# A change to a kernel

A Trainium2 kernel in raw Bass. Each change is traced through the code before it is run; then its result is given, and at the end why.

## The inputs

From the reference program:

~~~python
D_MODEL = 1024
BATCH = 1
SEQ = 256
DEPTH = 2
CHUNK = 64
Q_BLOCK = 128
N_A_LAYERS = DEPTH // 2
N_B_LAYERS = DEPTH - N_A_LAYERS
SSM_GROUP = 16
SSM_GROUPS = D_MODEL // SSM_GROUP
SSM_STATE = 64
DT_MIN = 0.001
DT_MAX = 0.1
N_HEADS = 16
QK_NOPE_DIM = 64
QK_ROPE_DIM = 32
V_HEAD_DIM = 64
Q_LORA_RANK = 256
KV_LORA_RANK = 256
ROPE_THETA = 10000.0
ATTN_SCALE = 1.0 / math.sqrt(QK_NOPE_DIM + QK_ROPE_DIM)
D_FF = ((8 * D_MODEL + 3 * 256 - 1) // (3 * 256)) * 256
EPS = 1e-6
DEPTH_2 = 1
N_META = 16
BLOCK_Q = 128
META_PAD = BLOCK_Q - N_META
ATTN_HEADS = 8
HEAD_DIM = 64
ATTN_WIDTH = ATTN_HEADS * HEAD_DIM
CONV_GROUPS = 8
CONV_WIDTH = 512
CONV_K = 3
D_FF_2 = 2816
NORM_EPS = 1e-6
IN_SPLITS = (ATTN_WIDTH, ATTN_WIDTH, ATTN_WIDTH, ATTN_HEADS,
             CONV_WIDTH, CONV_WIDTH, CONV_WIDTH, D_MODEL, D_MODEL)
IN_COLS = ATTN_WIDTH * 3 + ATTN_HEADS + CONV_WIDTH * 3 + D_MODEL * 2
_drawn_inputs = setup_inputs
def setup_inputs(seed=0):
    out = dict(first_inputs(seed))
    for name, value in second_inputs(seed + 1).items():
        if name != "x":
            out[name + "_2"] = value
    return out
def setup_inputs(seed=0):
    import zlib
    import numpy as np
    out = dict(_drawn_inputs(seed))
    spreads = {}
    factors = {'norm1_g': 8.0,
     'norm2_g': 4.294,
     's5_lam_re': 200.0,
     's5_log_dt': 2.708,
     's5_b_re': 3.537,
     's5_b_im': 3.44,
     's5_c_re': 3.438,
     's5_c_im': 3.49,
     's5_b_glu': 8.0,
     'kv_ada_b': 6.524,
     'kv_norm_g': 8.0,
     'kv_a_norm_g': 8.0,
     'k_nope_norm_g': 8.0,
     'k_rope_norm_g': 8.0,
     'mla_q_norm_g': 8.0,
     'mla_q_nope_norm_g': 8.0,
     'mla_q_rope_norm_g': 8.0,
     'b_forget_2': 95.088,
     'g_ffn2_post_2': 16.714,
     'meta_tokens_2': 6.545,
     'g_ffn1_pre_2': 8.0,
     'g_ffn1_post_2': 8.0,
     'g_mix_pre_2': 4.634,
     'g_mix_post_2': 7.512,
     'g_ffn2_pre_2': 3.071}
    for name, (base, spread) in spreads.items():
        noise = np.random.default_rng([zlib.crc32(name.encode()), seed]).standard_normal(out[name].shape)
        drawn = base * np.exp(spread * noise) if base else spread * noise
        out[name] = __import__('jax').numpy.asarray(drawn.astype(out[name].dtype))
    for name, factor in factors.items():
        out[name] = (out[name] * factor).astype(out[name].dtype)
    return out
~~~

## The kernel

This version passes the check below. Parts that the changes do not touch are left out, as marked.

~~~python
import math
import numpy as np
import concourse.bass as bass
from concourse import mybir
from contextlib import ExitStack
D = 1024
SEQ = 256
NMETA = 16
TALL = SEQ + NMETA
F = 2816
P = 128
KT = D // P
# ... lines 13 to 91 left out
def build(nc, A, out):
    fp32, i32, f32r = mybir.dt.float32, mybir.dt.int32, mybir.dt.float32r
    ALU, ACT, AX = mybir.AluOpType, mybir.ActivationFunctionType, mybir.AxisListType
    MUL, ADD, SUB = ALU.mult, ALU.add, ALU.subtract
    ctx = ExitStack()
    with ctx:
# ... lines 98 to 102 left out
        SQ = sb("SQ", [P, KT, TALL])
# ... lines 104 to 106 left out
        MOD = sb("MOD", [P, 112])
        GS = sb("GS", [P, 5, KT])
# ... lines 109 to 111 left out
        SG = sb("SG", [P, 2, 2, TALL])
# ... lines 113 to 115 left out
        SMALL = sb("SMALL", [P, 64])
# ... lines 117 to 119 left out
        HH = sb("HH", [P, KT, TALL], f32r)
# ... lines 121 to 125 left out
        PARTS = sb("PARTS", [P, ARENA_F], f32r)
        PS = ctx.enter_context(nc.psum_tensor("PS", [P, 8, 512], fp32))
# ... lines 128 to 143 left out
        HL, at = arena(at, KT, TALL, area=PARTS)
# ... lines 145 to 222 left out
        GB = SMALL[:, 40:48].rearrange("p (a b) -> p a b", a=2)
# ... lines 224 to 262 left out
        AT = {}
# ... lines 264 to 272 left out
        FFN = {}
# ... lines 274 to 319 left out
        names = """unit_done rope_used v_proj uq_packed kv_packed const_loaded x_loaded meta_loaded vrow_zero vrow_loaded c_loaded s5_loaded b_loaded cm_loaded pos_loaded bf_loaded
            tr_ready tr_used lam_ready lam_used bt_ready bt_used ct_ready ct_used cact_ready late_loaded cexp_ready lrow_dve lrow_act
            b_pow c_pow ct_exp bd_exp k_ready k_used r_ready kw_laid s_done gelu_read ada_sum
            z_ready meta_used row_copied ada_cols turn_sin turn_cos xt_ready res_ready norm_sq norm_sum norm_stat norm_std norm_scaled h_ready
            ada_used bu_ready prod_ready v_ready y_ready gelu_ready sig_ready
            silu_ready hid_ready kv_sq kv_stat kv_std kv_norm kr_rot kr_done hp_proj hp_sq hp_stat hp_ln hp_raw hp_std hp_scaled hp_rot hp_done
            v_copied hk_scaled hk_ready s_ready smax_ready exp_ready prob_ready pt_ready pt_copied o_ready o_copied
            rope_sin rope_ang meta_ready qk_copied v2_copied f_act meta_sum f_ready fb_ready fq_ready fb_copied fq_copied
            ada_acc ada_turn gelu_hi w_hi w_lo norm_hi hid_hi hid_lo o_hi post_scaled rope_cos mix_sum mix_hi conv_raw conv_hi o2_hi s2_ready s2_sb s2_max s2_exp s2_prob pt2_ready pt2_copied o2_ready o2_copied
            c_copied u_ready conv_ready gate_ready mix_ready mix_part out_copied stored
            gate_scaled up_read shift_hi rc_ready rc_copied f_scaled gat_scaled yg_ready xo_ready xo_copied yo_ready row_std
            dve_step act_step pool_step""".split()
        ada_loaded = [sem(f"ada_loaded{h}") for h in range(3)]
        S = {n: sem(n) for n in names}
        R_INIT, R_GLU, R_FFN0, R_WO, R_FFN1, R_Y2, R_X2, R_YM, R_XM, R_Y3, R_X3 = range(11)
        NORM_IN = [R_INIT, R_GLU, R_FFN0, R_WO, R_FFN1, R_Y2, R_X2, R_YM, R_XM, R_Y3]
        STAT_BANK = [5, 4, 0, 7, 7, 0, 7, 4, 7, 4]
        N_TOK = [SEQ] * 4 + [TALL] * 3 + [SEQ] * 3
        FFN_TOK = [SEQ, SEQ, TALL, SEQ]
        FFNS = ["ffn0", "ffn1", "ffn2", "ffn3"]
        FFN_H = [1, 3, 4, 6]
        FFN_OUT = [R_FFN0, R_FFN1, R_Y2, R_Y3]
# ... lines 342 to 357 stand in the diff
            n = 2 * (s - ADA_LAST)
            return AT["ada_gap"] + n if n < 4 else AT["ada_late"] + n - 4
        KEYS = ((NMETA, P), (NMETA + P, P), (0, NMETA))
        def x_of(n):
            if n in (5, 7, 9):
                return YB[:, :, 0:N_TOK[n]]
# ... lines 364 to 369 left out
        T_COARSE, T_FINE = (v.unsqueeze(1).broadcast_to([P, PAIRS, 8]) for v in
# ... lines 371 to 375 left out
        def _(sp):
# ... lines 377 to 384 left out
            while u < len(UNITS):
# ... lines 386 to 392 left out
                gate, g0, up, up0, down = FFN[kts]
                gate, up, down = (w.rearrange("p k (n c) -> p k n c", c=256) for w in (gate, up, down))
# ... lines 395 to 417 left out
        def _(pool):
# ... lines 419 to 435 left out
            for name, n in HEAD_GAINS:
# ... lines 437 to 439 left out
                pool.dma_start(VROW[at:at + 1, 1, 0:n * c].rearrange("p (n c) -> p n c", n=n),
                             src.unsqueeze(1).broadcast_to([1, n, c])).then_inc(S["vrow_loaded"], 16)
# ... lines 442 to 450 left out
            for n in range(2 * len(ADA_FFN0 + ADA_FFN1)):
# ... lines 452 to 455 left out
                if n >= 3:
                    pool.wait_ge(S["ada_sum"], n - 2)
                pool.dma_start(ADW[:, n % 3, :, :], w[:, 4 * h:4 * h + 4, at * 512:(at + 1) * 512]).then_inc(ada_loaded[n % 3], 16)
        @block.scalar
        def _(act):
            steps = [0]
            def link(ins):
                steps[0] += 1
                ins.then_inc(S["act_step"], 1)
                act.wait_ge(S["act_step"], steps[0])
            def squares(n, label=None):
                x, T = x_of(n), N_TOK[n]
                for m in range(KT):
                    if label is not None and m == KT - 2:
                        w_highs(label, 0, 1)
                    if n in (1, 2, 5, 7) and m == KT - 2:
                        nc.scalar.preload_act_table_set("natural_log_exp_and_others")
                    act.wait_ge(S["res_ready"], KT * NORM_IN[n] + m + 1)
                    nc.scalar.activation(SQ[:, m, 0:T], x[:, m, :], ACT.Square).then_inc(S["norm_sq"], 1)
# ... lines 475 to 481 left out
            def gained(n, gains, m0, m1):
                x, T = x_of(n), N_TOK[n]
                for m in range(m0, m1):
                    act.wait_ge(S["res_ready"], KT * NORM_IN[n] + m + 1)
                    nc.scalar.activation(HH[:, m, 0:T], x[:, m, :], ACT.Copy, scale=gains[:, m:m + 1]).then_inc(S["norm_hi"], 1)
            def squared(n, m0, m1):
                x, T = x_of(n), N_TOK[n]
                for m in range(m0, m1):
                    act.wait_ge(S["res_ready"], KT * NORM_IN[n] + m + 1)
                    nc.scalar.activation(SQ[:, m, 0:T], x[:, m, :], ACT.Square).then_inc(S["norm_sq"], 1)
            def gains(name):
                return VEC[:, VAT[name]:VAT[name] + KT]
            def shift(n, col):
                for m in range(KT):
                    act.wait_ge(S["norm_scaled"], KT * SCALED[n] + m + 1)
                    nc.scalar.activation(H[:, m, 0:SEQ], H[:, m, 0:SEQ], ACT.Identity,
                                         bias=MOD[:, col + m:col + m + 1]).then_inc(S["h_ready"], 1)
            def high(n, col=None):
                T = N_TOK[n]
                for m in range(KT):
                    act.wait_ge(S["norm_scaled"], KT * SCALED[n] + m + 1)
                    if col is None:
                        ins = nc.scalar.copy(HH[:, m, 0:T], SQ[:, m, 0:T])
                    else:
                        ins = nc.scalar.activation(HH[:, m, 0:T], SQ[:, m, 0:T], ACT.Identity,
                                                   bias=MOD[:, col + m:col + m + 1])
                    ins.then_inc(S["norm_hi"], 1)
            def w_high(u, i=None, at=None):
                n = 16 * (u // SLOTS + 1)
                act.wait_ge(w_loaded[u % SLOTS], n if i is None else i * 16 + n)
                w = width(u if at is None else at)
                nc.scalar.copy(WH[:, u % SLOTS, 0:w], RING[:, u % SLOTS, 0:w]).then_inc(S["w_hi"], 1)
            def w_highs(label, *which):
                for n in which:
                    w_high(AT[label] + n)
# ... lines 517 to 534 stand in the diff
                    nc.scalar.copy(HIDHP[:, j, :, 0:T], SG[:, p, :, 0:T]).then_inc(S["hid_hi"], 1)
                    w_high(u0 + 2 * q + 5, i)
                if f == 0:
                    for j in range(MT):
                        pair(j, j % 2, j)
                    for d in range(4, 16):
                        w_high(u0 + 2 * MT + d)
# ... lines 542 to 547 left out
                for j in range(8, MT):
                    pair(j, j % 2, j)
                for d in range(4, 16):
                    w_high(u0 + 2 * MT + d)
                    if f == 1 and d in (6, 10, 14):
                        m = (d - 6) // 2
                        gained(4, gains("g_ffn1_pre_2"), m, m + 2)
                        squared(4, m, m + 2)
                    if f == 3 and d == 10:
                        for b in range(4):
                            act.wait_ge(S["xo_ready"], b + 1)
                            nc.scalar.copy(OUTT[:, b // 2, (b % 2) * 512:(b % 2) * 512 + 512], PS[:, b, :]).then_inc(S["xo_copied"], 1)
# ... lines 560 to 567 left out
            nc.scalar.activation(LROW[0:PAIRS, 2, :].rearrange("p (g n) -> p g n", g=2),
                                 LROW[0:PAIRS, 3, 0:2].unsqueeze(2).broadcast_to([PAIRS, 2, NST]), ACT.Exp).then_inc(S["lrow_act"], 1)
            act.dma_start(SG[0:NMETA, :, :, :].rearrange("p a b c -> p (a b c)")[:, 0:D], A["meta_tokens_2"]).then_inc(S["meta_loaded"], 16)
# ... lines 571 to 573 left out
            for b in range(2):
                act.wait_ge(S["xt_ready"], b + 1)
                nc.scalar.copy(X[:, 2 * b:2 * b + 2, NMETA:], PS[:, b, :].rearrange("p (m t) -> p m t", m=2)).then_inc(S["res_ready"], 2)
            act.wait_ge(S["lrow_dve"], 2)
            nc.scalar.activation(LT[:, 13, :], LT[:, 6, :], ACT.Sin).then_inc(S["lrow_act"], 1)
            nc.scalar.activation(LT[:, 14, :], LT[:, 7, :], ACT.Sin, scale=-1.0, bias=hpi).then_inc(S["lrow_act"], 1)
            act.dma_start(BF[:, :], A["b_forget_2"].rearrange("a h -> h a")).then_inc(S["bf_loaded"], 16)
            for b in range(2, 4):
                act.wait_ge(S["xt_ready"], b + 1)
                nc.scalar.copy(X[:, 2 * b:2 * b + 2, NMETA:], PS[:, b, :].rearrange("p (m t) -> p m t", m=2)).then_inc(S["res_ready"], 2)
# ... lines 584 to 587 left out
            nc.scalar.activation(HOT[:, :, 5], PS[:, 4, 0:KT], ACT.Silu).then_inc(S["cexp_ready"], 1)
            half = [CN[:, C_HALF + g:C_HALF + g + 1] for g in range(2)]
            def row_copy(s):
# ... lines 591 to 593 left out
                nc.scalar.copy(ROWS[:, s % 2, :], PS[:, 4 if s < ADA_FRONT else 7, :]).then_inc(S["row_copied"], 1)
            def rows_copy():
                act.wait_ge(S["unit_done"], ada_unit(ADA_FRONT - 1) + 2)
                nc.scalar.copy(ROWS[:, 0, :], PS[:, 4, :]).then_inc(S["row_copied"], ADA_FRONT - ADA_FIRST)
            def meta_copy():
                act.wait_ge(S["meta_ready"], 1)
                nc.scalar.copy(X[:, :, 0:NMETA], PS[:, 6, 0:KT * NMETA].rearrange("p (m t) -> p m t", m=KT)).then_inc(S["meta_used"], 1)
# ... lines 601 to 628 left out
            def bt_out(k):
                for i in range(2):
                    act.wait_ge(S["bt_ready"], 2 * k + i + 1)
                    src = PS[:, 2 * i:2 * i + 2, :].rearrange("p b (k n) -> p (b k) n", n=P)
                    nc.scalar.copy(BT4[k][i], src).then_inc(S["bt_used"], 1)
# ... lines 634 to 641 left out
            def gelu(kt):
                act.wait_ge(S["y_ready"], kt + 1)
                nc.scalar.activation(SQ[:, kt, 0:SEQ], PS[:, 5 + kt % 2, 0:SEQ], ACT.Gelu_apprx_tanh).then_inc(S["gelu_read"], 1)
                act.wait_ge(S["gelu_read"], kt + 1)
                nc.scalar.copy(HH[:, kt, 0:SEQ], SQ[:, kt, 0:SEQ]).then_inc(S["gelu_hi"], 1)
# ... lines 647 to 662 left out
            act.wait_ge(S["ada_used"], 1)
# ... lines 664 to 666 left out
            nc.scalar.activation(by_pair(COS), by_pair(COS), ACT.Sin, scale=-TWO_PI, bias=hpi).then_inc(S["turn_sin"], 1)
# ... lines 668 to 670 left out
            nc.scalar.activation(RMUL[:, :, 1:], R4[:, 0, :].unsqueeze(2).broadcast_to([P, PAIRS, NCH - 1]), ACT.Copy)
            nc.scalar.activation(RMUL[:, :, 0:1], R4[:, 0, :].unsqueeze(2), ACT.Copy, scale=0.0).then_inc(S["r_ready"], 1)
# ... lines 673 to 676 left out
            for kt in range(KT):
                gelu(kt)
                if kt in (1, 2):
                    w_highs("glu", kt - 1)
                if kt == 4:
                    rows_copy()
            w_highs("glu", 2, 3)
            for c in range(4):
                act.wait_ge(S["unit_done"], AT["glu"] + c + 1)
                if c >= 2:
                    act.wait_ge(S["res_ready"], KT * R_GLU + 2 * (c - 1))
                for half in range(2):
                    nc.scalar.activation(SG[:, c % 2, half, 0:SEQ], PS[:, 2 * (c % 2) + half, 0:SEQ], ACT.Sigmoid,
# ... lines 690 to 699 stand in the diff
            act.dma_start(POSI[:, :], A["positions"].broadcast_to([P, SEQ])).then_inc(S["pos_loaded"], 16)
            for m in range(KT):
                act.wait_ge(S["hk_scaled"], m + 1)
                nc.scalar.activation(HK[:, m, :], HK[:, m, :], ACT.Identity, bias=MOD[:, KV_SHIFT + m:KV_SHIFT + m + 1])\
                    .then_inc(S["hk_ready"], 1)
            shift(2, 48 + ADA_SHIFT1)
            act.wait_ge(S["rope_ang"], 1)
            nc.scalar.activation(SINQ[:, :], POSF[:, 0, :], ACT.Sin)
            nc.scalar.activation(COSQ[:, :], POSF[:, 1, :], ACT.Sin, scale=-1.0, bias=hpi)\
# ... lines 709 to 711 left out
            for b in range(3):
                rows = P if b < 2 else ROPE
                nc.scalar.activation(SQ[0:rows, b, 0:SEQ], PS[0:rows, b, 0:SEQ], ACT.Square).then_inc(S["kv_sq"], 1)
            act.wait_ge(S["unit_done"], AT["dq"] + 1)
            for b in range(3, 5):
                nc.scalar.activation(SQ[:, b, 0:SEQ], PS[:, b, 0:SEQ], ACT.Square).then_inc(S["kv_sq"], 1)
            act.wait_ge(S["kv_stat"], 1)
            nc.scalar.activation(STD[:, :], PS[:, 5, :], ACT.Ln, bias=eps)
# ... lines 720 to 724 left out
            for s in range(11):
# ... lines 726 to 730 left out
                if s >= 1:
# ... lines 732 to 735 left out
                    nc.scalar.activation(SDH[:, s1, :], PS[:, 2 + s1 % 2, :], ACT.Ln, bias=eps).then_inc(S["hp_ln"], 1)
# ... lines 737 to 740 left out
            for n in range(4):
# ... lines 742 to 745 left out
                nc.scalar.copy(VT[:, n % 2, n // 2 * 512:(n // 2 + 1) * 512], PS[:, V_BANK[n], :]).then_inc(S["v_copied"], 1)
            for h in range(HEADS1 + 4):
                if h < HEADS1:
# ... lines 749 to 753 left out
                    nc.scalar.activation(q, PS[:, bank, 0:P], ACT.Exp, bias=SMALL[:, b:b + 1], accum_out=SMALL[:, b + 2:b + 3])
                    nc.scalar.activation(k, PS[:, bank, P:3 * P], ACT.Exp, bias=SMALL[:, b + 1:b + 2], accum_out=SMALL[:, b + 3:b + 4])\
                        .then_inc(S["exp_ready"], 1)
                if 2 <= h <= HEADS1 + 1:
# ... lines 758 to 761 left out
                    nc.scalar.copy(PT1[:, g % 4, :], PS[:, 2 + g % 2, 0:3 * P]).then_inc(S["pt_copied"], 1)
                if h == 11:
                    act.wait_ge(S["unit_done"], AT["ada_late"] + 2 * ADA_LATE)
                    act.wait_ge(S["ada_cols"], ADA_LAST + 2)
                    nc.scalar.copy(ROWS[:, 0, :], PS[:, 7, :]).then_inc(S["row_copied"], 1)
                if h >= 5 and h % 2 == 1:
                    k = (h - 5) // 2
                    act.wait_ge(S["o_ready"], k + 1)
# ... lines 770 to 776 stand in the diff
                gained(3, GS[:, 3, :], 2 * c, 2 * c + 2)
                if c != 2:
                    w_highs("ffn1", c - c // 3)
                squared(3, 2 * c, 2 * c + 2)
            w_highs("ffn1", 3)
            std(3)
            silu_ffn(1)
            w_highs("ffn2", 0, 1)
            gained(4, gains("g_ffn1_pre_2"), 6, 8)
            w_highs("ffn2", 2)
            squared(4, 6, 8)
            w_highs("ffn2", 3)
            std(4)
            silu_ffn(2)
            squares(5, "q2")
            std(5)
            gained(6, gains("g_mix_pre_2"), 0, KT)
            w_highs("q2", 2)
            squared(6, 0, KT)
# ... lines 796 to 808 left out
            nc.scalar.activation(FROW[0:HEADS2, 3, :], FROW[0:HEADS2, 2, :], ACT.Ln, bias=one[0:HEADS2]).then_inc(S["f_act"], 1)
# ... lines 810 to 812 left out
            for i in range(11):
# ... lines 814 to 823 left out
                if 2 <= i <= HEADS2 + 1:
# ... lines 825 to 829 left out
                    nc.scalar.copy(PT2[0:NMETA, g % 2, 384:640], PS[0:NMETA, 3, 0:SEQ]).then_inc(S["pt2_copied"], 1)
                if i >= 4 and i % 2 == 0:
                    k = (i - 4) // 2
                    act.wait_ge(S["o2_ready"], 2 * k + 2)
                    nc.scalar.copy(O2H[:, k, :], PS[:, 4, 0:SEQ]).then_inc(S["o2_hi"], 1)
                if i == 4:
                    act.wait_ge(S["conv_raw"], 1)
                    nc.scalar.copy(CBH, SQ[:, 4:8, 0:SEQ]).then_inc(S["conv_hi"], 1)
# ... lines 838 to 842 left out
            for m in range(KT):
                act.wait_ge(S["mix_sum"], m + 1)
                nc.scalar.copy(HH[:, m, 0:SEQ], SQ[:, m, 0:SEQ]).then_inc(S["mix_hi"], 1)
# ... lines 846 to 860 left out
        def _(dve):
            steps = [0]
            def link(ins):
                steps[0] += 1
                ins.then_inc(S["dve_step"], 1)
                dve.wait_ge(S["dve_step"], steps[0])
            V = nc.vector
            def rstd(n):
                dve.wait_ge(S["norm_std"], n + 1)
# ... lines 870 to 874 left out
            def low(n, gains, col=None):
                rstd(n)
                x, T = x_of(n), N_TOK[n]
                for m in range(KT + 2):
                    if m < KT:
                        V.scalar_tensor_tensor(SQ[:, m, 0:T], x[:, m, :], gains[:, m:m + 1], RSTD[:, 0:T], MUL, MUL)\
                            .then_inc(S["norm_scaled"], 1)
                    if m >= 2:
                        k = m - 2
                        dve.wait_ge(S["norm_hi"], KT * IN_PARTS[n] + k + 1)
                        if col is None:
                            ins = V.tensor_tensor(HL[:, k, 0:T], SQ[:, k, 0:T], HH[:, k, 0:T].bitcast(fp32), SUB)
                        else:
                            ins = V.scalar_tensor_tensor(HL[:, k, 0:T], SQ[:, k, 0:T], MOD[:, col + k:col + k + 1],
                                                         HH[:, k, 0:T].bitcast(fp32), ADD, SUB)
                        ins.then_inc(S["h_ready"], 1)
            def rest(n, gains, m0, m1):
                x, T = x_of(n), N_TOK[n]
                for m in range(m0, m1):
                    dve.wait_ge(S["norm_hi"], KT * IN_PARTS[n] + m + 1)
                    V.scalar_tensor_tensor(HL[:, m, 0:T], x[:, m, :], gains[:, m:m + 1], HH[:, m, 0:T].bitcast(fp32), MUL, SUB)\
                        .then_inc(S["h_ready"], 1)
            def tile_sums(n):
                T, i = N_TOK[n], 3 * SUMMED.index(n)
                sq = [SQ[:, m:m + 2, 0:T] for m in range(0, KT, 2)]
                dve.wait_ge(S["norm_sq"], KT * n + 4)
                V.tensor_tensor(sq[0], sq[0], sq[1], ADD).then_inc(S["norm_sum"], 1)
                dve.wait_ge(S["norm_sq"], KT * n + KT)
                V.tensor_tensor(sq[2], sq[2], sq[3], ADD).then_inc(S["norm_sum"], 1)
                dve.wait_ge(S["norm_sum"], i + 2)
                V.tensor_tensor(sq[0], sq[0], sq[2], ADD).then_inc(S["norm_sum"], 1)
# ... lines 906 to 913 left out
            def w_lows(label, *which):
                for n in which:
                    w_low(AT[label] + n)
            def ada_sum(n):
                s, h = n // 2, n % 2
                acc = SUM_ROWS[s % 3 if s < len(ADA_FFN0) else s - len(ADA_FFN0)]
                dve.wait_ge(ada_loaded[n % 3], 16 * (n // 3 + 1))
                if h == 0 and 2 <= s < len(ADA_FFN0):
                    dve.wait_ge(S["ada_cols"], ADA_FRONT + max(s - 2, 0))
                if h == 0 and s >= len(ADA_FFN0):
                    dve.wait_ge(S["ada_cols"], ADA_LAST + len(ADA_MLA))
                if h == 1:
                    dve.wait_ge(S["ada_sum"], n)
                for k in range(4 * h, 4 * h + 4):
                    if k == 0:
                        ins = V.tensor_scalar(acc, ADW[:, n % 3, k % 4, :], CACT[:, k:k + 1], None, MUL)
                    else:
                        ins = V.scalar_tensor_tensor(acc, ADW[:, n % 3, k % 4, :], CACT[:, k:k + 1], acc, MUL, ADD)
                    if k % 4 < 3:
                        link(ins)
                ins.then_inc(S["ada_sum"], 1)
            def ffn(f):
# ... lines 936 to 979 stand in the diff
                    pair(i * 2, 0, 0, i)
                    pair(i * 2 + 1, 1, 1, i)
                for j in range(8, MT):
                    pair(j, j % 2, j)
            def down_used(f, gate_col=None, following=None):
                u0 = AT[FFNS[f]] + 2 * MT
                for m in range(KT):
                    if m % 2 == 0:
                        c = m // 2
                        if c < 3:
                            for d in range(4 * c + 4, 4 * c + 7):
                                w_low(u0 + d)
                                if f == 0 and d < 4 * c + 6 and MT - 2 * c + d < 2 * len(ADA_FFN0):
                                    ada_sum(MT - 2 * c + d)
                        elif f == 0:
                            ada_acc(1, len(ADA_FFN0))
                        elif following is not None:
                            w_lows(following, 0)
                        dve.wait_ge(S["unit_done"], u0 + 4 * c + 4)
                    T = FFN_TOK[f]
                    y = PS[:, DOWN0_BANK[m % 4] if f == 0 else 4 + m % 4, 0:T]
                    if gate_col is None:
                        V.tensor_copy(YB[:, m, 0:T], y).then_inc(S["res_ready"], 1)
                        if f == 3:
                            V.tensor_scalar(H[:, m, 0:T], y, GH[:, 2, m:m + 1], None, MUL).then_inc(S["yg_ready"], 1)
                    else:
                        V.scalar_tensor_tensor(X[:, m, NMETA:], y, MOD[:, gate_col + m:gate_col + m + 1],
                                               X[:, m, NMETA:], MUL, ADD).then_inc(S["res_ready"], 1)
# ... lines 1008 to 1012 left out
            def post(n, k, following, following_gains):
# ... lines 1014 to 1016 left out
                for m in range(KT + 2):
# ... lines 1018 to 1020 left out
                    if 1 <= m <= KT:
                        dve.wait_ge(S["post_scaled"], posts[0] * KT + m)
                        V.tensor_tensor(x[:, m - 1, :], x[:, m - 1, :], y[:, m - 1, :], ADD).then_inc(S["res_ready"], 1)
# ... lines 1024 to 1026 left out
            def modulation(c0, c1, raw=None):
                link(V.tensor_tensor(MOD[:, c0:c1], PS[:, 7, c0:c1] if raw is None else raw, VEC[:, c0:c1], ADD))
# ... lines 1029 to 1069 left out
            def b_set(k):
# ... lines 1071 to 1077 left out
                V.tensor_tensor(dst[:, 0, :, :], dst[:, 0, :, :], BTMP[:, 1, :, :], SUB).then_inc(S["b_pow"], 1)
# ... lines 1079 to 1127 left out
            def c_set(k):
# ... lines 1129 to 1135 left out
                V.tensor_tensor(a[:, 1, :, :], a[:, 1, :, :], t[:, 0, :, :], SUB).then_inc(S["c_pow"], 1)
# ... lines 1137 to 1147 left out
            V.tensor_tensor(MOD[:, 0:8], PS[:, 7, 0:8], VEC[:, 0:8], ADD).then_inc(S["ada_used"], 1)
# ... lines 1149 to 1160 left out
            def turned(kt):
# ... lines 1162 to 1164 left out
                V.tensor_tensor(pc[:, :, 1, :], pc[:, :, 1, :], ps[:, :, 0, :], SUB).then_inc(S["v_ready"], 1)
# ... lines 1166 to 1199 left out
            w_lows("glu", 0)
            for kt in range(KT):
                dve.wait_ge(S["gelu_hi"], kt + 1)
                V.tensor_tensor(HL[:, kt, 0:SEQ], SQ[:, kt, 0:SEQ], HH[:, kt, 0:SEQ].bitcast(fp32), SUB).then_inc(S["gelu_ready"], 1)
            w_lows("glu", 1, 2, 3)
            dve.wait_ge(S["ada_cols"], ADA_FRONT)
            modulation(16, 4 * ADA_FRONT)
# ... lines 1207 to 1213 stand in the diff
                link(V.tensor_tensor(v, v, SQ[:, m, 0:SEQ], MUL))
                V.scalar_tensor_tensor(X[:, m, NMETA:], v, MOD[:, ADA_GATE1 + m:ADA_GATE1 + m + 1], X[:, m, NMETA:], MUL, ADD)\
# ... lines 1216 to 1223 stand in the diff
            turned_modulation(0, 40, 48, 0)
            down_used(0, ADA_GATE2)
            dve.wait_ge(S["ada_turn"], 2)
            for c0, c1, j in ((96, 112, 0), (48, 64, 4)):
                turned_modulation(1, c0, c1, j)
            gain(2, 48 + ADA_SCALE1, VAT["norm1_g"] + KT)
            link(gain(4, KV_SCALE, VAT["kv_norm_g"]))
            rstd(2)
            scaled(2, GS[:, 4, :], HK, "hk_scaled")
            scaled(2, GS[:, 2, :], H, "norm_scaled")
# ... lines 1234 to 1238 left out
            link(V.tensor_scalar(POSF[R, 1, :], POSF[R, 1, :], MAGIC, None, SUB))
# ... lines 1240 to 1300 left out
            for s in range(10):
# ... lines 1302 to 1305 left out
                if s == 3:
                    dve.wait_ge(S["dve_step"], steps[0])
                    V.tensor_copy(KH[NOPE:QK1, :, :], KR[K, 1, :].unsqueeze(1).broadcast_to([ROPE, HEADS1, SEQ])).then_inc(S["kr_done"], 1)
# ... lines 1309 to 1323 left out
            def heads_low(k):
                dve.wait_ge(S["o_hi"], k + 1)
                V.tensor_tensor(OAL[:, k, :], PS[:, 4 + k % 2, 0:SEQ], OAH[:, k, :].bitcast(fp32), SUB).then_inc(S["o_copied"], 1)
# ... lines 1327 to 1344 left out
                    heads_low((h - 6) // 2)
            w_lows("wo", 0)
            for k in (6, 7):
                heads_low(k)
            dve.wait_ge(S["ada_cols"], ADA_LAST + len(ADA_MLA))
            dve.wait_ge(S["pt_copied"], HEADS1)
# ... lines 1351 to 1357 stand in the diff
                if m % 2 == 0:
                    dve.wait_ge(S["unit_done"], AT["wo"] + m // 2 + 1)
                V.scalar_tensor_tensor(X[:, m, NMETA:], PS[:, (6 + m) % 8, 0:SEQ], MOD[:, 48 + ADA_GATE1 + m:49 + ADA_GATE1 + m],
                                       X[:, m, NMETA:], MUL, ADD).then_inc(S["res_ready"], 1)
                if m % 2:
                    rest(3, GS[:, 3, :], m - 1, m + 1)
                if m in (1, 3):
                    w_lows("ffn1", m // 2)
            w_lows("ffn1", 2)
            tile_sums(3)
            w_lows("ffn1", 3)
            ffn(1)
            down_used(1, 48 + ADA_GATE2, "ffn2")
            w_lows("ffn2", 1, 2)
            tile_sums(4)
            w_lows("ffn2", 3)
            ffn(2)
            down_used(2, None, "q2")
            w_lows("q2", 1)
# ... lines 1377 to 1381 left out
            V.tensor_tensor(XMETA, HH[:, :, 0:32].bitcast(fp32), HL[:, :, 0:32].bitcast(fp32), ADD).then_inc(S["meta_sum"], 1)
# ... lines 1383 to 1443 left out
            def heads2_low(k):
                dve.wait_ge(S["o2_hi"], k + 1)
                V.tensor_tensor(O2L[:, k, :], PS[:, 4, 0:SEQ], O2H[:, k, :].bitcast(fp32), SUB).then_inc(S["o2_copied"], 1)
# ... lines 1447 to 1452 left out
            for i in range(11):
# ... lines 1454 to 1492 left out
                if i == 3:
                    V.tensor_tensor(SQ[:, 4:8, 0:SEQ], CB[:, :, :], CC[:, :, 0:SEQ], MUL).then_inc(S["conv_raw"], 1)
                if i >= 4 and i % 2 == 0:
                    heads2_low((i - 4) // 2)
                if i == 5:
                    dve.wait_ge(S["conv_hi"], 1)
                    V.tensor_tensor(CBL, SQ[:, 4:8, 0:SEQ], CBH.bitcast(fp32), SUB).then_inc(S["conv_ready"], 1)
            for c in range(2):
                dve.wait_ge(S["unit_done"], AT["attn_br"] + c + 1)
                dve.wait_ge(S["gate_ready"], 2)
                for m in range(4 * c, 4 * c + 7):
# ... lines 1504 to 1506 left out
                    if 4 * c + 1 <= m < 4 * c + 5:
                        k = m - 1
                        dve.wait_ge(S["mix_part"], KT + k + 1)
                        V.tensor_tensor(SQ[:, k, 0:SEQ], GAT[:, k, :], GAT[:, KT + k, :], ADD).then_inc(S["mix_sum"], 1)
# ... lines 1511 to 1518 left out
            for m in range(KT):
                if m % 2 == 0:
                    dve.wait_ge(S["unit_done"], AT["w_out"] + m // 2 + 1)
                V.tensor_copy(YB[:, m, 0:SEQ], PS[:, OUT_BANK[m], 0:SEQ]).then_inc(S["res_ready"], 1)
# ... lines 1523 to 1538 left out
        def _(pe):
# ... lines 1540 to 1544 left out
            def stat(n):
                T = N_TOK[n]
                if n in SUMMED:
                    pe.wait_ge(S["norm_sum"], 3 * SUMMED.index(n) + 3)
                    for m in range(2):
                        ins = mm(PS[:, STAT_BANK[n], 0:T], ones1024, SQ[:, m, 0:T], m == 0, m == 1)
                    ins.then_inc(S["norm_stat"], 1)
                    return
                for m in range(KT):
                    pe.wait_ge(S["norm_sq"], KT * n + m + 1)
                    ins = mm(PS[:, STAT_BANK[n], 0:T], ones1024, SQ[:, m, 0:T], m == 0, m == KT - 1)
                ins.then_inc(S["norm_stat"], 1)
            def linear(u, banks, src, T, first=None, k0=0):
# ... lines 1558 to 1560 left out
                for t, b in enumerate(banks):
                    for k in range(kts):
                        if first is not None and t == 0:
                            pe.wait_ge(S[first[0]], first[1] + k + 1)
# ... lines 1565 to 1569 left out
            def keep_warm(n, bank):
                for k in range(n):
                    mm(PS[:, bank, 0:SEQ], ident, CN[:, C_ID:C_ID + SEQ], True, True)
# ... lines 1573 to 1580 left out
            def linear3(u, banks, src, T, first=None):
# ... lines 1582 to 1584 left out
                for t, b in enumerate(banks):
                    for k in range(kts):
                        if first is not None and t == 0:
                            pe.wait_ge(S[first[0]], first[1] + k + 1)
# ... lines 1589 to 1613 left out
            def ada_cols(s):
# ... lines 1615 to 1619 left out
                if s >= 4:
                    pe.wait_ge(S["ada_used"], 1)
# ... lines 1622 to 1641 left out
            def ada_ffn1(i):
                pe.wait_ge(S["ada_sum"], 2 * (len(ADA_FFN0) + i) + 2)
# ... lines 1644 to 1646 left out
            def ada_part(s):
                n, j = (0, s) if s < 2 else (1, s - 2)
                pe.wait_ge(S["ada_sum"], 2 * s + 2)
# ... lines 1650 to 1656 left out
            def ada_cols_front():
                pe.wait_ge(S["row_copied"], ADA_FRONT)
                pe.wait_ge(S["ada_used"], 1)
# ... lines 1660 to 1664 left out
            def outer(u, src, T, first, sides):
                split(u + sides[-1])
                w = [parts(v, KT, 256) for v in (u, u + 1)]
                for k in range(KT):
                    pe.wait_ge(S["h_ready"], first + k + 1)
                    for side in sides:
                        for t in range(2):
                            ins = mm3(PS[:, 2 * side + t, 0:T], [v[:, k, t * P:(t + 1) * P] for v in w[side]],
                                      [v[:, k, 0:T] for v in src], k == 0, k == KT - 1)
                        if k == KT - 1:
# ... lines 1675 to 1687 stand in the diff
                        if f == 0 and side == 1 and q >= 2 and q % 2 == 0:
                            for s in range(SUMS_BY_PAIR[q - 2] // 2, SUMS_BY_PAIR[q] // 2):
                                ada_part(s)
# ... lines 1691 to 1718 stand in the diff
                        gate_up(j, j, j % 2)
                else:
                    with pe.Fori(1, MT // 2) as i:
                        gate_up(i * 2, 0, 0, i)
                        gate_up(i * 2 + 1, 1, 1, i)
                    gate_up(MT - 1, MT - 1, 0)
                u0 += 2 * MT
                pe.wait_ge(S["hid_ready"], hb + MT - 1)
                pe.wait_ge(S["hid_lo"], hb + MT - 1)
                def down(c, i, h):
                    u, k0, k1 = u0 + 4 * c + h, DOWN_K[h], DOWN_K[h + 1]
# ... lines 1730 to 1737 left out
                if f == 0:
                    for c in range(4):
                        if c >= 2:
                            pe.wait_ge(S["res_ready"], KT * R_FFN0 + 2 * c - 2)
                        for h in range(4):
# ... lines 1743 to 1746 left out
                            if c == 0 and h == 3:
                                pe.wait_ge(S["hid_lo"], hb + MT)
# ... lines 1749 to 1752 left out
                if f == 3:
                    for c in range(4):
                        if c >= 2:
                            pe.wait_ge(S["res_ready"], KT * FFN_OUT[f] + 2 * c - 2)
                            pe.wait_ge(S["yg_ready"], 2 * c - 2)
                        for h in range(4):
                            if c == 0 and h == 3:
                                pe.wait_ge(S["hid_lo"], hb + MT)
# ... lines 1761 to 1771 left out
                with pe.Fori(0, 2) as i:
                    for c in range(2):
                        pe.wait_ge(S["res_ready"], i * 4 + (KT * FFN_OUT[f] + 2 * c - 2))
                        for h in range(4):
                            if c == 0 and h == 3:
                                pe.wait_ge(S["hid_lo"], hb + MT)
# ... lines 1778 to 1815 left out
            pe.wait_ge(S["res_ready"], KT)
# ... lines 1817 to 1905 left out
            pe.wait_ge(S["ada_used"], 1)
            keep_warm(3, 7)
# ... lines 1908 to 1917 left out
                if kt == 2:
                    ada_rows(9)
                if kt == 5:
                    ada_cols_front()
            for c in range(4):
# ... lines 1923 to 1930 stand in the diff
            u = AT["kva"]
            loaded(u)
            w = slot(u, KT, 288)
            for b, (c0, n) in enumerate(((0, P), (P, P), (2 * P, ROPE))):
                for k in range(KT):
# ... lines 1936 to 1941 left out
            linear(AT["dq"], [3, 4], H, SEQ, first=("h_ready", KT * 2))
            pe.wait_ge(S["kv_sq"], 5)
            for i, (b, c0) in enumerate(((0, 0), (3, SEQ))):
                for k in range(2):
                    mm(PS[:, 5, c0:c0 + SEQ], ones256, SQ[:, b + k, 0:SEQ], k == 0, k == 1)
            mm(PS[0:ROPE, 6, 0:SEQ], blk32[0:ROPE, 0:ROPE], SQ[0:ROPE, 2, 0:SEQ], True, True).then_inc(S["kv_stat"], 1)
# ... lines 1948 to 2174 left out
            for c in range(2, 4):
                if c == 3:
                    pe.wait_ge(S["res_ready"], KT * R_YM + 1)
# ... lines 2178 to 2204 left out
~~~

## The check

Each version is built for the chip and then run in the instruction-level simulator with its race detector on. The run must end, and the outputs must be finite and agree with the reference within bounds. A version can fail by a data race, a semaphore race, a deadlock, NaN or inf, wrong values, a read of memory that it has not written, or a refusal by the build. The simulator fills memory that was never written with NaN and refuses most reads of bytes that still belong to an earlier tile. The race detector takes semaphore waits and drains, with what follows from them, as order. Queue order serves between TensorE's matmuls and transposes, except in the row-tile case below; on another engine it does not order a compute instruction's write after an earlier compute instruction's read, whatever the distance. It also counts as data races, when nothing orders them, two engines on one PSUM bank and 32-partition quadrant, reads included; two matmuls from different row tiles of one tiling mode into one bank and quadrant; and two Pool instructions in which different Q7 cores both read or both write the same 16 partitions, the cores being counted from each operand's start partition. A wait on an engine's compute instruction covers its earlier compute instructions. Most reads of SBUF or PSUM bytes last written under another tensor's name are refused, padding included.

## Change 1, to the kernel above

~~~diff
--- before.py
+++ after.py
@@ -342,16 +342,21 @@
         MT = FT // 2
         ADA_SHIFT1, ADA_SCALE1, ADA_GATE1, ADA_SHIFT2, ADA_SCALE2, ADA_GATE2 = range(0, 48, 8)
         KV_SHIFT, KV_SCALE = 96, 104
-        SCALED = {0: 0, 1: 1, 2: 2}
+        SCALED = {0: 0, 2: 1}
         FFN_NORM = [1, 3, 4, 8]
-        SUMMED = [3, 4, 6, 8]
+        SUMMED = [1, 3, 4, 6, 8]
         IN_PARTS = {1: 0, 3: 1, 4: 2, 6: 3, 8: 4}
         PART_BANK = (4, 5)
         DOWN0_BANK = (2, 3, 6, 7)
+        SIDE0_BANK = (0, 2, 6)
         S_BANK = (0, 1)
         OUT_BANK = (0, 1, 2, 3, 5, 6, 7, 0)
         ADA_LAST = ADA_FRONT + len(ADA_FFN0)
         ADA_LATE = len(ADA_MLA) - 2
+        def sides(f, j, p):
+            if f == 0:
+                return [PS[:, SIDE0_BANK[(2 * j + side) % 3]:SIDE0_BANK[(2 * j + side) % 3] + 2, :] for side in range(2)]
+            return [PS[:, 4 * p + 2 * side:4 * p + 2 * side + 2, :] for side in range(2)]
         def ada_unit(s):
             if s < ADA_FRONT:
                 return 2 * s
@@ -517,18 +522,12 @@
             def silu_ffn(f):
                 T, u0, base = FFN_TOK[f], AT[FFNS[f]], MT * f
                 def pair(j, p, q, i=None):
-                    if f == 0:
-                        act.wait_ge(S["unit_done"], j * 2 + (u0 + 2))
-                        if not (isinstance(j, int) and j < 2):
-                            act.wait_ge(S["hid_lo"], j + (base - 1))
-                        ins = nc.scalar.activation(SG[:, p, :, 0:T], PS[:, 2 * p, :].rearrange("p (a t) -> p a t", t=T), ACT.Silu)
+                    act.wait_ge(S["gate_scaled"], j + (base + 1))
+                    if f < 2:
+                        for t in range(2):
+                            ins = nc.scalar.activation(SG[:, p, t, 0:T], SG[:, p, t, 0:T], ACT.Silu, bias=GB[:, p, t:t + 1])
                     else:
-                        act.wait_ge(S["gate_scaled"], j + (base - MT + 1))
-                        if f == 1:
-                            for t in range(2):
-                                ins = nc.scalar.activation(SG[:, p, t, 0:T], SG[:, p, t, 0:T], ACT.Silu, bias=GB[:, p, t:t + 1])
-                        else:
-                            ins = nc.scalar.activation(SG[:, p, :, 0:T], SG[:, p, :, 0:T], ACT.Silu)
+                        ins = nc.scalar.activation(SG[:, p, :, 0:T], SG[:, p, :, 0:T], ACT.Silu)
                     ins.then_inc(S["silu_ready"], 1)
                     w_high(u0 + 2 * q + 4, i)
                     act.wait_ge(S["hid_ready"], j + (base + 1))
@@ -690,10 +689,15 @@
                                          bias=vec("s5_b_glu", 2 * c + half)).then_inc(S["sig_ready"], 1)
                 if 1 <= c < 3:
                     w_highs("ffn0", c - 1)
-            squares(1)
+            act.wait_ge(S["ada_used"], 2)
+            nc.scalar.copy(HH[:, :, SEQ:SEQ + 2], MOD[:, ADA_SHIFT2:ADA_SHIFT2 + KT].unsqueeze(2).broadcast_to([P, KT, 2]))\
+                .then_inc(S["shift_hi"], 1)
+            act.wait_ge(S["unit_done"], AT["glu"] + 4)
+            for c in range(4):
+                gained(1, GS[:, 1, :], 2 * c, 2 * c + 2)
+                squared(1, 2 * c, 2 * c + 2)
+            w_highs("ffn0", 2, 3)
             std(1)
-            high(1, ADA_SHIFT2)
-            w_highs("ffn0", 2, 3)
             silu_ffn(0)
             squares(2)
             std(2)
@@ -770,7 +774,7 @@
                     nc.scalar.copy(OAH[:, k, :], PS[:, 4 + k % 2, 0:SEQ]).then_inc(S["o_hi"], 1)
                     if k >= 4:
                         w_highs("wo", k - 4)
-            act.wait_ge(S["ada_used"], 2)
+            act.wait_ge(S["ada_used"], 3)
             nc.scalar.copy(HH[:, :, SEQ:SEQ + 2], MOD[:, 48 + ADA_SHIFT2:56 + ADA_SHIFT2].unsqueeze(2).broadcast_to([P, KT, 2]))\
                 .then_inc(S["shift_hi"], 1)
             for c in range(4):
@@ -936,44 +940,42 @@
                 T, u0, base = FFN_TOK[f], AT[FFNS[f]], MT * f
                 by_token = RSTD[:, 0:T].unsqueeze(1).broadcast_to([P, 2, T])
                 def pair(j, p, q, i=None):
+                    up = SQ[:, 2 * p:2 * p + 2, 0:T]
+                    gate_side, up_side = sides(f, j, p)
+                    if f == 1 and isinstance(j, int):
+                        for n in {1: (20,), 8: (21, 22), 9: (23,)}.get(j, ()):
+                            ada_sum(n)
+                    dve.wait_ge(S["unit_done"], j * 2 + (u0 + 1))
+                    if f < 2:
+                        V.tensor_copy(GB[:, p, 0:2], gate_side[:, :, T])
+                    V.tensor_tensor(SG[:, p, :, 0:T], gate_side[:, :, 0:T], by_token, MUL).then_inc(S["gate_scaled"], 1)
                     if f == 0:
                         for n in range(SUMS_BY_PAIR[j], SUMS_BY_PAIR[j + 1]):
                             ada_sum(n)
-                        dve.wait_ge(S["silu_ready"], j + (base + 1))
-                        ins = V.tensor_tensor(SG[:, p, :, 0:T], SG[:, p, :, 0:T], PS[:, 2 * p + 1, :].rearrange("p (a t) -> p a t", t=T), MUL)
+                    dve.wait_ge(S["unit_done"], j * 2 + (u0 + 2))
+                    if f < 2:
+                        V.tensor_copy(GB[:, p, 2:4], up_side[:, :, T])
+                        if f == 1 and isinstance(j, int) and j == MT - 1:
+                            modulation(88, 96, PS[:, 3, 384:392])
+                    V.tensor_tensor(up, up_side[:, :, 0:T], by_token, MUL).then_inc(S["up_read"], 1)
+                    dve.wait_ge(S["silu_ready"], j + (base + 1))
+                    dve.wait_ge(S["up_read"], j + (base + 1))
+                    if f < 2:
+                        for t in range(2):
+                            ins = V.scalar_tensor_tensor(SG[:, p, t, 0:T], up[:, t, :], GB[:, p, 2 + t:3 + t], SG[:, p, t, 0:T], ADD, MUL)
                     else:
-                        up = SQ[:, 2 * p:2 * p + 2, 0:T]
-                        if f == 1 and isinstance(j, int):
-                            for n in {1: (20,), 8: (21, 22), 9: (23,)}.get(j, ()):
-                                ada_sum(n)
-                        dve.wait_ge(S["unit_done"], j * 2 + (u0 + 1))
-                        if f == 1:
-                            V.tensor_copy(GB[:, p, 0:2], PS[:, 4 * p:4 * p + 2, T])
-                        V.tensor_tensor(SG[:, p, :, 0:T], PS[:, 4 * p:4 * p + 2, 0:T], by_token, MUL).then_inc(S["gate_scaled"], 1)
-                        dve.wait_ge(S["unit_done"], j * 2 + (u0 + 2))
-                        if f == 1:
-                            V.tensor_copy(GB[:, p, 2:4], PS[:, 4 * p + 2:4 * p + 4, T])
-                            if isinstance(j, int) and j == MT - 1:
-                                modulation(88, 96, PS[:, 3, 384:392])
-                        V.tensor_tensor(up, PS[:, 4 * p + 2:4 * p + 4, 0:T], by_token, MUL).then_inc(S["up_read"], 1)
-                        dve.wait_ge(S["silu_ready"], j + (base + 1))
-                        dve.wait_ge(S["up_read"], j + (base - MT + 1))
-                        if f == 1:
-                            for t in range(2):
-                                ins = V.scalar_tensor_tensor(SG[:, p, t, 0:T], up[:, t, :], GB[:, p, 2 + t:3 + t], SG[:, p, t, 0:T], ADD, MUL)
-                        else:
-                            ins = V.tensor_tensor(SG[:, p, :, 0:T], SG[:, p, :, 0:T], up, MUL)
+                        ins = V.tensor_tensor(SG[:, p, :, 0:T], SG[:, p, :, 0:T], up, MUL)
                     ins.then_inc(S["hid_ready"], 1)
                     w_low(u0 + 2 * q + 4, i)
                     dve.wait_ge(S["hid_hi"], j + (base + 1))
                     V.tensor_tensor(HIDLP[:, j, :, 0:T], SG[:, p, :, 0:T], HIDHP[:, j, :, 0:T].bitcast(fp32), SUB)\
                         .then_inc(S["hid_lo"], 1)
                     w_low(u0 + 2 * q + 5, i)
+                rstd(FFN_NORM[f])
                 if f == 0:
                     for j in range(MT):
                         pair(j, j % 2, j)
                     return
-                rstd(FFN_NORM[f])
                 pair(0, 0, 0)
                 pair(1, 1, 1)
                 with dve.Fori(1, 4) as i:
@@ -1207,7 +1209,8 @@
             gain(1, ADA_SCALE2, VAT["norm2_g"])
             for k, (name, c) in enumerate((("g_ffn1_post_2", 0.5), ("g_mix_post_2", 1.0), ("g_ffn2_post_2", 0.5))):
                 ins = V.tensor_scalar(GH[:, k, :], VEC[:, VAT[name]:VAT[name] + KT], c, None, MUL)
-            link(ins)
+            ins.then_inc(S["ada_used"], 1)
+            dve.wait_ge(S["ada_used"], 2)
             for m in range(KT):
                 dve.wait_ge(S["sig_ready"], m + 1)
                 v = SG[:, m // 2 % 2, m % 2, 0:SEQ]
@@ -1216,8 +1219,13 @@
                     .then_inc(S["res_ready"], 1)
                 if m in (3, 5):
                     w_lows("ffn0", m // 2 - 1)
-            low(1, GS[:, 1, :], ADA_SHIFT2)
-            w_lows("ffn0", 2, 3)
+            dve.wait_ge(S["shift_hi"], 1)
+            V.tensor_tensor(HL[:, :, SEQ:SEQ + 2], MOD[:, ADA_SHIFT2:ADA_SHIFT2 + KT].unsqueeze(2).broadcast_to([P, KT, 2]),
+                            HH[:, :, SEQ:SEQ + 2].bitcast(fp32), SUB)
+            rest(1, GS[:, 1, :], 0, KT)
+            w_lows("ffn0", 2)
+            tile_sums(1)
+            w_lows("ffn0", 3)
             ffn(0)
             ada_acc(0, 2)
             dve.wait_ge(S["ada_turn"], 1)
@@ -1351,7 +1359,7 @@
             modulation(72, 88, PS[:, 2, 384:400])
             gain(3, 48 + ADA_SCALE2, VAT["norm2_g"] + KT).then_inc(S["ada_used"], 1)
             w_lows("wo", 1, 2, 3)
-            dve.wait_ge(S["shift_hi"], 1)
+            dve.wait_ge(S["shift_hi"], 2)
             V.tensor_tensor(HL[:, :, SEQ:SEQ + 2], MOD[:, 48 + ADA_SHIFT2:56 + ADA_SHIFT2].unsqueeze(2).broadcast_to([P, KT, 2]),
                             HH[:, :, SEQ:SEQ + 2].bitcast(fp32), SUB)
             for m in range(KT):
@@ -1675,13 +1683,10 @@
                             ins.then_inc(S["unit_done"], 1)
             def ffn(f):
                 T, u0, hb = FFN_TOK[f], AT[FFNS[f]], MT * f
-                TM = T + 2 if f == 1 else T
+                TM = T + 2 if f < 2 else T
                 def gate_up(j, q, p, i=None, first=None):
                     if not (isinstance(j, int) and j < 2):
-                        if f == 0:
-                            pe.wait_ge(S["hid_ready"], j + (hb - 1))
-                        else:
-                            pe.wait_ge(S["up_read"], j + (hb - MT - 1))
+                        pe.wait_ge(S["up_read"], j + (hb - 1))
                     for side in range(2):
                         u = u0 + 2 * q + side
                         split(u, i)
@@ -1691,28 +1696,27 @@
                         if f == 1 and side == 1 and isinstance(j, int) and j == MT - 1:
                             ada_ffn1(0)
                             ada_ffn1(1)
-                        if f >= 1 and isinstance(j, int) and j == 1 and side == 1:
+                        if isinstance(j, int) and j == 1 and side == 1:
                             pe.wait_ge(S["norm_std"], FFN_NORM[f] + 1)
+                        if f == 0 and side == 1:
+                            pe.wait_ge(S["gate_scaled"], j)
                         w = parts(u, KT, 256)
                         for t in range(2):
                             for k in range(KT):
                                 if first is not None and side == 0 and t == 0:
                                     pe.wait_ge(S["h_ready"], first + k + 1)
-                                o = PS[:, 2 * p + side, t * SEQ:(t + 1) * SEQ] if f == 0 else PS[:, 4 * p + 2 * side + t, 0:TM]
+                                o = sides(f, j, p)[side][:, t, 0:TM]
                                 ins = mm3(o, [v[:, k, t * P:(t + 1) * P] for v in w],
                                           [v[:, k, 0:TM] for v in (HH, HL)], k == 0, k == KT - 1)
                         ins.then_inc(S["unit_done"], 1)
-                if f == 0:
-                    gate_up(0, 0, 0, first=KT * FFN_H[f])
+                if f == 1:
+                    pe.wait_ge(S["res_ready"], KT * R_WO + 6)
+                if f in (0, 3):
+                    outer(u0, (HH, HL), TM, KT * FFN_H[f], (0, 1))
                 else:
-                    if f == 1:
-                        pe.wait_ge(S["res_ready"], KT * R_WO + 6)
-                    if f == 3:
-                        outer(u0, (HH, HL), TM, KT * FFN_H[f], (0, 1))
-                    else:
-                        outer(u0, (HH, HL), TM, KT * FFN_H[f], (0,))
-                        outer(u0, (HH, HL), TM, KT * FFN_H[f], (1,))
-                    stat(FFN_NORM[f])
+                    outer(u0, (HH, HL), TM, KT * FFN_H[f], (0,))
+                    outer(u0, (HH, HL), TM, KT * FFN_H[f], (1,))
+                stat(FFN_NORM[f])
                 gate_up(1, 1, 1)
                 if f == 0:
                     for j in range(2, MT):
@@ -1923,8 +1927,6 @@
                 if c >= 2:
                     pe.wait_ge(S["sig_ready"], 2 * (c - 1))
                 linear3(AT["glu"] + c, [2 * (c % 2), 2 * (c % 2) + 1], (HH, HL), SEQ, first=("gelu_ready", 0) if c == 0 else None)
-            stat(1)
-            keep_warm(6, 7)
             ffn(0)
             stat(2)
             keep_warm(5, 7)
~~~

### Trace

**Step 1. Inventory, in diff order.**
- Tables: `SCALED` drops norm 1, `SUMMED` gains norm 1 at index 0, and `SIDE0_BANK` and `sides()` are new.
- ACT `silu_ffn`: all f wait on `gate_scaled`, and f<2 uses bias `GB`. The f0 waits on `unit_done` and `hid_lo` go.
- ACT after the GLU: `ada_used`>=2, the shift into HH columns 256:258, `shift_hi`, a wait on all GLU units, `gained(1)`/`squared(1)`, then w_highs 2,3 before `std(1)`.
- ACT in attention: the `ada_used` wait goes from 2 to 3.
- DVE `ffn`: one path with `by_token`, GB (SMALL 40:48) and `up` in SQ 0:4. Counts use `base`. `rstd` comes first for every f.
- DVE GLU: `link(ins)` becomes `ada_used` plus a wait for 2.
- DVE before ffn0: `low` becomes a shift remainder in HL, `rest`, `tile_sums(1)`. The later `shift_hi` wait becomes 2.
- PE: TM=258 for f0, waits on `up_read`/`gate_scaled`, `outer` for f0, and `stat(1)` moved inside. `keep_warm(6,7)` goes.

**Step 2. Bank rotation, MT=11.** `(2*j+side)%3` picks pairs of banks.
- j=0: gate 0,1; up 2,3. `outer` writes `PS[:, 2*side+t]`, the same banks.
- j=1: gate 6,7; up 0,1.
- j=2: gate 2,3; up 6,7.
- j=3: gate 0,1; up 2,3.
- j=9: gate 0,1; up 2,3.
- j=10: gate 6,7; up 0,1.

Gate j reuses the banks of up j-2. `pe.wait_ge(S["up_read"], j + (hb - 1))` gives 1 for j=2, so up 0 has been read. Up j reuses the banks of gate j-1, and `pe.wait_ge(S["gate_scaled"], j)` requires gates 0..j-1 read. For j=1 the value is 1 and banks 0,1 are free. The GB copies come before the counted instruction on DVE, so the waits cover them too.

**Step 3. Banks 4,5 and the first use of 6,7.** `stat(1)` writes bank 4 and `std(1)` reads it. `ada_part` runs from q=2, after the j=1 side-1 wait on `norm_std`>=2, so ACT's read is over. Can j=1 hit a live bank 6 or 7? The GELU read of 6 precedes `gelu_hi`, hence `gelu_ready` and the GLU matmuls. `modulation(16, 4*ADA_FRONT)` reads bank 7 before `rest(1)` increments `h_ready`, which `outer` awaited. The removed `keep_warm` already overwrote bank 7 columns 0:256 here. `ada_part`'s own lines are left out; the only printed name for its banks is `PART_BANK = (4, 5)`.

**Step 4. Hand-over to down.** `DOWN0_BANK` is 2,3,6,7. Column block c=0 writes 2,3, last used by up 9, and `hid_ready`>=10 covers that read. Block c=1 writes 6,7, which pair 10's gate holds. At c=0, h=3 PE waits `hid_lo`>=11, so pair 10 is finished before c=1. Up 10 sits in 0,1, which down does not touch. No collision is left.

**Step 5. Counts.**
- `norm_scaled`: 8 from norm 0, then 8 from `scaled(2, ...)`. `shift(2)` waits 8*1+m+1: right.
- `norm_hi`: `IN_PARTS[1]`=0, and `gained(1)` gives 8. The next norm starts at 8.
- `h_ready`: `rest(1)` adds 8 as `low` did, and `outer` starts at 8*1.
- `norm_sum`: norm 1 takes 1..3. Norm 3 has i=3, waits 5 and then PE waits 6.
- `norm_sq`: waits of 12 and 16 for n=1, after norm 0's 8.
- `gate_scaled`/`up_read`: ffn0 now adds 11 to each, and base for f1 is 11.
- `ada_used`: 1, then 2 after the GH operations, 3 at `gain(3)`. ACT waits 2 and 3.
- `shift_hi`: 1, then 2.

**Step 6. Inputs of norm 1.** ACT reads `MOD[:, 24:32]` and `GS[:, 1, :]` after `ada_used`>=2, whose instruction follows `modulation` and `gain(1)` on DVE. `gained(1)` overwrites HH 0:256 while GLU matmuls might read it; `act.wait_ge(S["unit_done"], AT["glu"] + 4)` closes that. `rest` writes HL only after `norm_hi`, so it inherits the order. The shift goes to columns 256:258, and the GLU reads 0:256. HL is allocated TALL=272 wide, so they fit. PE's read of HL 256:258 is covered by `h_ready`, and of HH by DVE's `shift_hi` wait before it. `squared(1)` overwrites SQ m after `res_ready` 8+m+1, which follows DVE's `v*SQ`.

**Step 7. Is the arithmetic equal?** Formerly the input was x·g·rstd + shift. Now columns 0:256 hold x·g, scaled by RSTD after the matmul, and column 256 gives W·shift. Gate is `SG = gate*rstd`, then Silu with bias GB 0:2; up is `(up + GB[2+t]) * SG`. It is the same function. `gate_side[:, :, T]` reads column 256, written since TM=258, and 258 fp32 fit a 512-column bank. Each t has its own bank, so no `first_mm` clears another open group.

**Step 8. DVE and ACT reuse of SG, SQ, GB.** The removed ACT `hid_lo` wait protected SG. DVE's gate write for pair j follows its own `hid_lo` read of pair j-2, and queue order alone is not enough. Between them, ACT's silu of j-1 waits `gate_scaled` j, issued after that read, and DVE waits `silu_ready` j in pair j-1. The chain orders it. SQ `up` and GB 2:4, read by `scalar_tensor_tensor`, are covered by `hid_ready` → ACT → `hid_hi`. GB 0:2, read by ACT, is covered by `silu_ready`. For pair 0, SQ 0:2 was read by PE's `stat(1)` and `tile_sums`; `rstd(1)` waits `norm_std`, which follows the statistic. SG from the GLU product is covered by the same path, since ACT waited `res_ready` 16. The read of GB 2:4 waits `up_read`, which covers the copy.

**Step 9. Cycle?** `outer` needs `h_ready` and weights 0,1, whose lows stand in the GLU loop at m=3,5. Weights 2,3: ACT makes highs before `std(1)`, DVE makes low 2, sums, low 3, then waits `norm_std`. `stat(1)` needs sums and stands after `outer`, before `gate_up(1)`. No ring. In pair j DVE scales the gate before `ada_sum`, so PE's `gate_scaled` wait at j+1 does not depend on pair j's sums. PE's `ada_part` at q needs sums from pairs below q, whose matmuls are already issued. The parts DVE awaits in pair j stand at most at q=j+1, with the same slack as the old `hid_ready` wait. `SUMS_BY_PAIR` is left out.

**Step 10. Unseen.** Where `SUM_ROWS` lies is left out. ffn0 now writes SQ 0:4 beside its use, a residual risk with no printed evidence against it. Preloading the Ln/Exp set for norm 1 is gone, but norms 3 and 4 also run `std` with none printed before it.

**Step 11. Weighing.** No fault was found. The riskiest new access is the up matmul into the banks of the previous pair's gate. `pe.wait_ge(S["gate_scaled"], j)` closes it, and the `hid_lo` wait at c=0, h=3 closes down's use of 6,7. The forecast is a pass, with hidden aliasing of SQ or SMALL as the remaining doubt.

Verdict before the run: it passes the check (chance of passing: 82 in 100).

### Result

The version passed the check.

## Why change 1 passed

A near version deadlocked:

~~~text
DeadlockException: Deadlock detected!
simulate(): machine quiescent with 20 timeline(s) still parked — deadlock:
  core 0 I-1022: parked on SemWait { wait: SyncWait { sync_type: semaphore, id: 154, ant_name: Some("res_ready"), wait_mode: sem_ge_imm, wait_value: Some(10), wait_reg: None }, receive_overhead_ns: 8 }
  core 0 I-108: parked on SemWait { wait: SyncWait { sync_type: semaphore, id: 107, ant_name: Some("unit_done"), wait_mode: sem_ge_imm, wait_value: Some(25), wait_reg: None }, receive_overhead_ns: 0 }
[cut]
~~~

From that version to this one:

~~~diff
--- before.py
+++ after.py
@@ -1220,8 +1220,7 @@
                 if m in (3, 5):
                     w_lows("ffn0", m // 2 - 1)
-                if m == 0:
-                    dve.wait_ge(S["shift_hi"], 1)
-                    V.tensor_tensor(HL[:, :, SEQ:SEQ + 2], MOD[:, ADA_SHIFT2:ADA_SHIFT2 + KT].unsqueeze(2).broadcast_to([P, KT, 2]),
-                                    HH[:, :, SEQ:SEQ + 2].bitcast(fp32), SUB)
+            dve.wait_ge(S["shift_hi"], 1)
+            V.tensor_tensor(HL[:, :, SEQ:SEQ + 2], MOD[:, ADA_SHIFT2:ADA_SHIFT2 + KT].unsqueeze(2).broadcast_to([P, KT, 2]),
+                            HH[:, :, SEQ:SEQ + 2].bitcast(fp32), SUB)
             rest(1, GS[:, 1, :], 0, KT)
             w_lows("ffn0", 2)
~~~

The DVE waits in the GLU tail are the tightest spot. ACT issues its shift copy, which increments `shift_hi`, only after its sigmoid loop. That loop waits `act.wait_ge(S["res_ready"], KT * R_GLU + 2 * (c - 1))`: 10 at c=2 and 12 at c=3. Those counts come from DVE's own GLU loop, one per m, starting from 8.

The passing version places `dve.wait_ge(S["shift_hi"], 1)` after that loop, when `res_ready` goes to 16. ACT can therefore finish c=2 and c=3, and needs only `ada_used` 2, incremented before DVE's loop, to run the copy.

The near version put the same wait under `if m == 0:`, after the update that brings `res_ready` to 9. DVE then needs `shift_hi`, which stands behind ACT's wait for 10, which only DVE's m=1 supplies. The message shows a wait on `res_ready` with `wait_value: Some(10)`; it is likely ACT's at c=2, as the engine is not named. The parked `unit_done` 25 is likely downstream, though its instruction is not identified.

The rule comes from the code: an engine held at a wait issues nothing behind it, so a wait must not precede that engine's own increments on which the awaited producer depends. The bank rotation also holds through `pe.wait_ge(S["gate_scaled"], j)` and the `up_read` wait.

On a chip. No chip run of this version is shown, and a pass in the simulator leaves that open.

The trace in hindsight. The forecast was right. Steps 2 and 4 recount correctly: gate 1 in banks 6,7, up 1 in 0,1, down block c=0 started behind `hid_ready` 10, and c=1 held by the `hid_lo` 11 wait at c=0, h=3. Steps 5 and 8 give the right counts and buffer orders. Step 9 says "No ring" after tracing weights, sums and `norm_std`, then goes on to the pair loops, but never sets DVE's `shift_hi` wait against ACT's `res_ready` waits of 10 and 12, the ring the near version closed. Step 6 uses that wait only as cover for HH. Steps 3, 9 and 10 leaned on left-out lines: `ada_part`'s banks, `SUMS_BY_PAIR` and `SUM_ROWS`. The pass settles the doubt over SQ and SMALL aliasing for the checker.

To carry over. When a change adds a wait on another engine's new increment, list every wait that engine passes before it increments, and check that the waiting engine has already issued all the increments those waits need, by loop trip and count.
